# Finer hi/lo splitting of the gate weight slabs during sparse attention, and an earlier start for the first feed-forward group's left operand

A Trainium2 kernel in raw Bass, reviewed for correctness before it was run.

## The reference

~~~python
import jax, jax.numpy as jnp
from jax import lax
import numpy as np
D_MODEL = 1024
BATCH = 1
SEQ = 512
DEPTH = 1
HEAD_DIM = 64
SB_HEADS = 8
SA_HEADS = 8
SA_KV_HEADS = 2
IDX_HEADS = 8
IDX_DIM = 32
TOPK_MAX = 256
Q_BLOCK = 128
D_FF = 4 * D_MODEL
EPS = 1e-6
SB_W = SB_HEADS * HEAD_DIM
SA_QW = SA_HEADS * HEAD_DIM
SA_KVW = SA_KV_HEADS * HEAD_DIM
IDX_QW = IDX_HEADS * IDX_DIM
SPLIT_SIZES = (SB_W, SB_W, SB_W, SA_QW, SA_KVW, SA_KVW, IDX_QW, IDX_DIM, IDX_HEADS, D_MODEL, D_MODEL)
PROJ_W = SB_W * 3 + SA_QW + 2 * SA_KVW + IDX_QW + IDX_DIM + IDX_HEADS + 2 * D_MODEL
kernel_name = "hybrid_stickbreak_dsa_gated_block"
def _rmsnorm(x, g):
    xf = x.astype(jnp.float32)
    xf = xf * lax.rsqrt(jnp.mean(xf * xf, axis=-1, keepdims=True) + EPS)
    return (xf * g.astype(jnp.float32)).astype(x.dtype)
def _split_cols(p):
    offs = np.cumsum(SPLIT_SIZES)[:-1].tolist()
    return jnp.split(p, offs, axis=-1)
def _stick_breaking(q, k, v):
    B, S, H, D = q.shape
    nblk = S // Q_BLOCK
    scale = D ** -0.5
    key_pos = jnp.arange(S)
    def block(i):
        qb = lax.dynamic_slice_in_dim(q, i * Q_BLOCK, Q_BLOCK, axis=1)
        z = jnp.einsum('bthd,bshd->bhts', qb, k,
                       preferred_element_type=jnp.float32) * scale
        qpos = i * Q_BLOCK + jnp.arange(Q_BLOCK)
        causal = key_pos[None, :] < qpos[:, None]
        log_beta = jax.nn.log_sigmoid(z)
        log_1mb = jnp.where(causal, jax.nn.log_sigmoid(-z), 0.0)
        later = lax.cumsum(log_1mb, axis=3, reverse=True) - log_1mb
        attn = jnp.where(causal, jnp.exp(log_beta + later), 0.0)
        return jnp.einsum('bhts,bshd->bthd', attn.astype(v.dtype), v)
    out = lax.map(block, jnp.arange(nblk))
    return out.transpose(1, 0, 2, 3, 4).reshape(B, S, H * D)
def _gather_rows(a, idx):
    return jax.vmap(lambda ab, ib: ab[ib])(a, idx)
def _dsa_attention(q, k, v, q_idx, k_idx, w_idx, slopes, top_k):
    B, S, Hq, D = q.shape
    Hkv = k.shape[2]
    G = Hq // Hkv
    Hi, Di = q_idx.shape[2], q_idx.shape[3]
    nblk = S // Q_BLOCK
    key_pos = jnp.arange(S)
    slopes_g = slopes.reshape(Hkv, G)
    def block(i):
        start = i * Q_BLOCK
        qpos = start + jnp.arange(Q_BLOCK)
        qb = lax.dynamic_slice_in_dim(q, start, Q_BLOCK, axis=1)
        qib = lax.dynamic_slice_in_dim(q_idx, start, Q_BLOCK, axis=1)
        wb = lax.dynamic_slice_in_dim(w_idx, start, Q_BLOCK, axis=1)
        rel = jnp.einsum('bthd,bsd->bths', qib, k_idx,
                         preferred_element_type=jnp.float32) * (Di ** -0.5)
        score = jnp.einsum('bth,bths->bts', wb.astype(jnp.float32), jax.nn.relu(rel))
        score = jnp.where(key_pos[None, None, :] <= qpos[None, :, None], score, -jnp.inf)
        _, idx = lax.top_k(score, top_k)
        valid = idx <= qpos[None, :, None]
        k_sel = _gather_rows(k, idx)
        v_sel = _gather_rows(v, idx)
        qg = qb.reshape(B, Q_BLOCK, Hkv, G, D)
        s = jnp.einsum('btgrd,btkgd->btgrk', qg, k_sel,
                       preferred_element_type=jnp.float32) * (D ** -0.5)
        dist = (qpos[None, :, None] - idx).astype(jnp.float32)
        s = s - slopes_g[None, None, :, :, None] * dist[:, :, None, None, :]
        s = jnp.where(valid[:, :, None, None, :], s, -jnp.inf)
        p = jax.nn.softmax(s, axis=-1)
        o = jnp.einsum('btgrk,btkgd->btgrd', p.astype(v.dtype), v_sel)
        return o.reshape(B, Q_BLOCK, Hq * D)
    out = lax.map(block, jnp.arange(nblk))
    return out.transpose(1, 0, 2, 3).reshape(B, S, Hq * D)
def setup_inputs(seed: int = 0) -> dict:
    key = jax.random.key(seed)
    ks = jax.random.split(key, 16)
    L = DEPTH
    def nrm(k, shape, fan_in):
        return jax.random.normal(k, shape, jnp.float32) * (fan_in ** -0.5)
    def gain(k, shape):
        return 1.0 + 0.02 * jax.random.normal(k, shape, jnp.float32)
    return {
        "x": jax.random.normal(ks[0], (BATCH, SEQ, D_MODEL), jnp.float32),
        "norm_mix": gain(ks[1], (L, D_MODEL)),
        "w_in": nrm(ks[2], (L, D_MODEL, PROJ_W), D_MODEL),
        "q_norm_sb": gain(ks[3], (L, HEAD_DIM)),
        "k_norm_sb": gain(ks[4], (L, HEAD_DIM)),
        "q_norm_sa": gain(ks[5], (L, HEAD_DIM)),
        "k_norm_sa": gain(ks[6], (L, HEAD_DIM)),
        "w_branch_sb": nrm(ks[7], (L, SB_W, D_MODEL), SB_W),
        "w_branch_sa": nrm(ks[8], (L, SA_QW, D_MODEL), SA_QW),
        "w_out": nrm(ks[9], (L, D_MODEL, D_MODEL), D_MODEL),
        "norm_mlp": gain(ks[10], (L, D_MODEL)),
        "w_ff1": nrm(ks[11], (L, D_MODEL, D_FF), D_MODEL),
        "w_ff2": nrm(ks[12], (L, D_FF, D_MODEL), D_FF),
    }
def reference(x, norm_mix, w_in, q_norm_sb, k_norm_sb, q_norm_sa, k_norm_sa,
              w_branch_sb, w_branch_sa, w_out, norm_mlp, w_ff1, w_ff2):
    B, S, _ = x.shape
    top_k = min(TOPK_MAX, S // 4)
    slopes = jnp.exp2(-8.0 * jnp.arange(1, SA_HEADS + 1, dtype=jnp.float32) / SA_HEADS)
    for l in range(DEPTH):
        h = _rmsnorm(x, norm_mix[l])
        proj = h @ w_in[l]
        (q_sb, k_sb, v_sb, q_sa, k_sa, v_sa,
         q_ix, k_ix, w_ix, g_sb, g_sa) = _split_cols(proj)
        q_sb = _rmsnorm(q_sb.reshape(B, S, SB_HEADS, HEAD_DIM), q_norm_sb[l])
        k_sb = _rmsnorm(k_sb.reshape(B, S, SB_HEADS, HEAD_DIM), k_norm_sb[l])
        v_sb = v_sb.reshape(B, S, SB_HEADS, HEAD_DIM)
        o_sb = _stick_breaking(q_sb, k_sb, v_sb)
        q_sa = _rmsnorm(q_sa.reshape(B, S, SA_HEADS, HEAD_DIM), q_norm_sa[l])
        k_sa = _rmsnorm(k_sa.reshape(B, S, SA_KV_HEADS, HEAD_DIM), k_norm_sa[l])
        v_sa = v_sa.reshape(B, S, SA_KV_HEADS, HEAD_DIM)
        q_ix = q_ix.reshape(B, S, IDX_HEADS, IDX_DIM)
        w_ix = w_ix * (IDX_HEADS ** -0.5)
        o_sa = _dsa_attention(q_sa, k_sa, v_sa, q_ix, k_ix, w_ix, slopes, top_k)
        merged = (jax.nn.sigmoid(g_sb) * (o_sb @ w_branch_sb[l])
                  + jax.nn.sigmoid(g_sa) * (o_sa @ w_branch_sa[l]))
        x = x + merged @ w_out[l]
        h2 = _rmsnorm(x, norm_mlp[l])
        x = x + jnp.square(jax.nn.relu(h2 @ w_ff1[l])) @ w_ff2[l]
    return x
_drawn_inputs = setup_inputs
def setup_inputs(seed=0):
    import zlib
    import numpy as np
    out = dict(_drawn_inputs(seed))
    spreads = {}
    factors = {'q_norm_sb': 8.0, 'k_norm_sb': 8.0, 'q_norm_sa': 8.0, 'k_norm_sa': 8.0, 'norm_mlp': 3.367}
    for name, (base, spread) in spreads.items():
        noise = np.random.default_rng([zlib.crc32(name.encode()), seed]).standard_normal(out[name].shape)
        drawn = base * np.exp(spread * noise) if base else spread * noise
        out[name] = __import__('jax').numpy.asarray(drawn.astype(out[name].dtype))
    for name, factor in factors.items():
        out[name] = (out[name] * factor).astype(out[name].dtype)
    return out
~~~

## The kernel before

This version passed the check below.

Parts that the change does not touch are left out, as marked.

~~~python
from contextlib import ExitStack
import concourse.bass as bass
from concourse import mybir
ALU = mybir.AluOpType
ACT = mybir.ActivationFunctionType
AX = mybir.AxisListType
F32 = mybir.dt.float32
F32R = mybir.dt.float32r
I32 = mybir.dt.int32
BF16 = mybir.dt.bfloat16
P = 128
S = 512
D = 1024
FF = 4 * D
TB = S // P
KD = D // P
HD = 64
SBH = 8
SAH, SAKV = 8, 2
GQ = SAH // SAKV
IXH, IXD = 8, 32
TOPK = min(256, S // 4)
EPS = 1e-6
MASKED = -1e30
TAKEN = -3e38
C_QSB, C_KSB, C_VSB, C_QSA, C_KVI = 0, 512, 1024, 1536, 2048
C_KW = 2560
C_GATE = 2600
RAW, CUT, SLAB = 4, 2, 2048
GROUPS = [C_KVI, C_QSB, C_KSB, C_QSA, C_VSB]
KVI, QSB, KSB, QSA, VSB = range(5)
SL_PROJ = 0
SL_GATE = SL_PROJ + 2 * len(GROUPS)
SL_BR = SL_GATE + 8
SL_OUT = SL_BR + 4
SL_FF = SL_OUT + 4
FG = 8
A11, S2, A12, S1, S4, S3, A22 = range(7)
HI = [A11, A12, S1, S2, S3, S4, A22]
PE_TURN = {FG - 2: [A11, S2, A12, S1, S3, S4, A22], FG - 1: [A11, S2, S1, A12, S3, S4, A22]}
LEFT_TURN = {FG - 1: [A11, A12, S2, S1, S3, S4, A22]}
RIGHT_TURN = {FG - 1: PE_TURN[FG - 1]}
def place(turns, g, q):
    return turns[g].index(q) if isinstance(g, int) and g in turns else q
OUT_PARTS = [(A12, 0, 0), (A12, 1, 0), (S3, 0, 0), (S3, 1, 0), (S4, 0, 0), (S4, 1, 0), (A22, 0, 0),
             (A22, 1, 0), (A22, 1, 1)]
PART = {A12: (0, 0), S1: (2, 1), S4: (0, 1), S3: (2, 1), A22: (2, 0)}
ZCOL = [0, 512, 1024, 896]
ZW = 1280
WARM = (1, 2)
def block_kernel(nc, x, norm_mix, w_in, q_norm_sb, k_norm_sb, q_norm_sa, k_norm_sa,
                 w_branch_sb, w_branch_sa, w_out, norm_mlp, w_ff1, w_ff2, out):
    ctx = ExitStack()
    with ctx:
        def sb(name, shape, dt, where=ctx):
            return where.enter_context(nc.sbuf_tensor(name, shape, dt))
        def sem(name):
            return ctx.enter_context(nc.semaphore(name))
# ... lines 59 to 124 left out
        SQ = 8
# ... lines 126 to 147 left out
        def home_at(g, q):
            return late_home[g, q] if isinstance(g, int) and (g, q) in late_home else home[q]
        tok = [slot(0), slot(1)]
        kw_sb = slot(6)
# ... lines 152 to 164 left out
        MOFF = [0, 128, 384, 768]
# ... lines 166 to 172 left out
        pT = [kv_sb[:, j].rearrange("p a b -> p (a b)").rearrange("p (g i r t) -> p g i r t", g=SAKV, i=4, r=2)
              for j in range(2)]
        ps = ctx.enter_context(nc.psum_tensor("ps", [P, 8 * S], F32))
        def bank(j, a=0, b=S):
            return ps[:, j * S + a:j * S + b]
        x_in = [sem(f"x_in{j}") for j in range(TB)]
        x2_in = [sem(f"x2_in{j}") for j in range(TB)]
        mix_row_in = sem("mix_row_in")
        one_row_made = sem("one_row_made")
        mix_spread = sem("mix_spread")
        mlp_gain_in = sem("mlp_gain_in")
        gains_in = sem("gains_in")
        half_in = [sem(f"half_in{j}") for j in range(2)]
        half_hi = sem("half_hi")
        half_cut = sem("half_cut")
        kw_in = sem("kw_in")
        raw_in = [sem(f"raw_in{j}") for j in range(RAW)]
        hi_done = sem("hi_done")
        lo_done = sem("lo_done")
        half_done = sem("half_done")
        pool_self = sem("pool_self")
        dve_self = sem("dve_self")
        act_self = sem("act_self")
        ident_done = sem("ident_done")
        const_made = sem("const_made")
        const_cut = sem("const_cut")
        dist_done = sem("dist_done")
        mask0 = sem("mask0")
        gain_t = sem("gain_t")
        gain_ready = sem("gain_ready")
        kw_hi_done = sem("kw_hi_done")
        kw_cut = sem("kw_cut")
        row_sq = sem("row_sq")
        half_sq = sem("half_sq")
        row_ready = sem("row_ready")
        row_scaled = sem("row_scaled")
        nt_done = sem("nt_done")
# ... lines 210 to 267 left out
        f1_relu = sem("f1_relu")
        f1_sq = sem("f1_sq")
        s_made = sem("s_made")
        l_hi = sem("l_hi")
# ... lines 272 to 284 left out
        def slab_source(i):
            if i < SL_GATE:
                g, half = divmod(i - SL_PROJ, 2)
                return [(0, P, 4, rows(win, half * 512, 4, GROUPS[g], 512))]
            if i < SL_BR:
                return [(0, P, 8, rows(win, 0, 8, C_GATE + 256 * (i - SL_GATE), 256))]
            if i < SL_OUT:
                q = i - SL_BR
# ... lines 293 to 302 left out
        def slab_used(i):
            if i < SL_GATE:
                g, half = divmod(i - SL_PROJ, 2)
                return (proj_done, 4 * g + 4) if half or g == 0 else (half_done, g)
            if i < SL_BR:
                return gate_done, 2 * (i - SL_GATE) + 2
            if i < SL_OUT:
                return br_done, 4 * (i - SL_BR) + 4
            n, half = divmod(i - SL_OUT, 2)
            return (wo_done, 4 * n + 4) if half or n == 1 else (half_done, len(GROUPS))
        def ff_arrived(j, g):
            return raw_in[(SL_FF + j) % RAW], 16 * g + slab_arrived(SL_FF - RAW + j)[1] + 16
        def ff_slab(n, half):
            if isinstance(n, int) and n == 0 and half == 0:
                return cut3_hi[:, :], cut3_lo[:, :]
            return cut_hi[:, half, :], cut_lo[:, half, :]
        def prod_end(g, q):
            return 14 * g + 2 * place(PE_TURN, g, q) + 2
        def cut_slot(i, part, k, nk):
            w = SLAB // nk
            return part[:, i % CUT, k * w:(k + 1) * w]
        def act_cut(i, part=0, parts=1):
            if part == 0:
                nc.scalar.wait_ge(*slab_arrived(i))
                if i >= CUT:
                    nc.scalar.wait_ge(*slab_used(i - CUT))
            w = SLAB // parts
            cut = nc.scalar.activation(cut_slot(i, cut_hi, part, parts), raw[:, i % RAW, part * w:(part + 1) * w], ACT.Copy)
            if part == parts - 1:
                cut.then_inc(hi_done, 1)
        def dve_cut(i, part=0, parts=1):
            nc.vector.wait_ge(hi_done, i + 1)
            w = SLAB // parts
            cut = nc.vector.tensor_tensor(cut_slot(i, cut_lo, part, parts), raw[:, i % RAW, part * w:(part + 1) * w],
                                          cut_slot(i, cut_hi, part, parts).bitcast(F32), ALU.subtract)
            if part == parts - 1:
                cut.then_inc(lo_done, 1)
        def stationary_weights(i, k, nk, col, dst, rhs_hi, rhs_lo, start, stop):
            w_hi = cut_slot(i, cut_hi, k, nk)[:, col:col + P]
            w_lo = cut_slot(i, cut_lo, k, nk)[:, col:col + P]
            nc.tensor.matmul(dst, w_hi, rhs_hi, start=start, stop=False)
            nc.tensor.matmul(dst, w_hi, rhs_lo, start=False, stop=False)
            return nc.tensor.matmul(dst, w_lo, rhs_hi, start=False, stop=stop)
        def moving_weights(i, k, dst, l_hi, l_lo, start, stop):
            w_hi, w_lo = cut_slot(i, cut_hi, k, 4), cut_slot(i, cut_lo, k, 4)
            nc.tensor.matmul(dst, l_hi, w_hi, start=start, stop=False)
            nc.tensor.matmul(dst, l_hi, w_lo, start=False, stop=False)
            return nc.tensor.matmul(dst, l_lo, w_hi, start=False, stop=stop)
        def proj_bank(g, m):
            return (0, 1, 6, 7)[m] if g == VSB else m
        def gate_bank(f):
            return 6 if f == 0 or f >= 8 and f % 2 else 7
        def score_bank(n):
            b, r = divmod(n // 2, GQ)
# ... lines 357 to 363 left out
        def _(sp):
# ... lines 365 to 382 left out
            for m in range(2, TB):
                sp.dma_start(x_tok[:, m, :], x_d[m * P:(m + 1) * P, :]).then_inc(x_in[m], 16)
            for j, g in enumerate((q_norm_sb, k_norm_sb, q_norm_sa, k_norm_sa)):
                sp.dma_start(gain_rows[j:j + 1, :].rearrange("o (a b) -> o a b", b=HD),
                             g.unsqueeze(1).to_broadcast([1, 2, HD])).then_inc(gains_in, 16)
# ... lines 388 to 450 left out
        def _(pool):
# ... lines 452 to 480 left out
            for g in range(4):
                nh = 2 if g == KVI else 8
                for m in range(TB):
                    if g == KSB and m != 2:
                        b = (1, 2, None, 3)[m]
                        pool.wait_ge(score_done, 8 * b)
                        diag = topmask[b][:, b * P:(b + 1) * P]
# ... lines 488 to 503 left out
            for n in range(32):
                b, w = n // 8, (n // 8 + 1) * P
                bias = sa_bias[n % 4][:, 0:w]
                if n == 4:
                    for i in range(SL_GATE + 2, SL_GATE + 5):
                        pool.wait_ge(hi_done, i + 1)
                        pool.wait_ge(lo_done, i)
                        pool.tensor_tensor(cut_lo[:, i % CUT, :], raw[:, i % RAW, :], cut_hi[:, i % CUT, :].bitcast(F32),
# ... lines 512 to 514 left out
                if n % 8 == 0:
                    if b:
                        pool.wait_ge(mask_ready, b)
                    link(pool.tensor_scalar(bias, dist[:, (3 - b) * P:S], -0.5, None, ALU.mult))
                    pool.tensor_tensor(bias, bias, topmask[b], ALU.add).then_inc(bias_done, 1)
                else:
                    pool.wait_ge(bias_done, n)
                    pool.tensor_scalar(bias, sa_bias[(n - 1) % 4][:, 0:w], 2.0 ** (sa_head(n - 1) - sa_head(n)), None,
                                       ALU.mult).then_inc(bias_done, 1)
            for f in range(8):
                pool.wait_ge(br_out, 8 * (f // 4) + 4 + f % 4 + 1)
                pool.tensor_tensor(gates[:, f, :], gates[:, f, :], gates[:, 8 + f, :], ALU.add).then_inc(mg_sum, 1)
            for m in range(TB):
                rows_rsqrt(TB + m)
            def left_low(g, q):
                pool.wait_ge(l_hi, 7 * g + HI.index(q) + 1)
                return pool.tensor_tensor(left_lo[:, q], left[q], left_hi[:, q].bitcast(F32), ALU.subtract).then_inc(l_lo, 1)
            def left_parts(g, first=False):
                if not first:
                    pool.wait_ge(l_lo, 7 * g)
                    pool.wait_ge(s_made, 4 * g)
                pool.wait_ge(f1_sq, 4 * g + 4)
                pool.tensor_tensor(sum_of[S1], h21, h22, ALU.add).then_inc(s_made, 1)
                left_low(g, A11)
                pool.wait_ge(s_made, 4 * g + 1)
                pool.tensor_tensor(sum_of[S2], sum_of[S1], h11, ALU.subtract).then_inc(s_made, 1)
                left_low(g, S2)
                pool.tensor_tensor(sum_of[S3], h11, h21, ALU.subtract).then_inc(s_made, 1)
                pool.wait_ge(s_made, 4 * g + 2)
                pool.tensor_tensor(sum_of[S4], h12, sum_of[S2], ALU.subtract).then_inc(s_made, 1)
                for q in (A12, S1, S4, S3, A22):
                    left_low(g, q)
            left_parts(0, first=True)
            with pool.Fori(1, FG - 1) as g:
                left_parts(g)
            def left_parts_last(g):
                pool.wait_ge(l_lo, 7 * g)
                pool.wait_ge(s_made, 4 * g)
                pool.wait_ge(f1_sq, 4 * g + 3)
                left_low(g, A11)
                pool.tensor_tensor(sum_of[S3], h11, h21, ALU.subtract).then_inc(s_made, 1)
                pool.wait_ge(f1_sq, 4 * g + 4)
                pool.tensor_tensor(sum_of[S1], h21, h22, ALU.add).then_inc(s_made, 1)
                pool.wait_ge(s_made, 4 * g + 2)
                pool.tensor_tensor(sum_of[S2], sum_of[S1], h11, ALU.subtract).then_inc(s_made, 1)
                left_low(g, A12)
                left_low(g, S2)
                left_low(g, S1)
                pool.wait_ge(s_made, 4 * g + 3)
                pool.tensor_tensor(sum_of[S4], h12, sum_of[S2], ALU.subtract).then_inc(s_made, 1)
                for q in (S3, S4, A22):
                    left_low(g, q)
            left_parts_last(FG - 1)
            for v, q in enumerate((S4, A22)):
                m, n = PART[q]
                for t in range(2):
# ... lines 571 to 574 left out
        def _(act):
            A = nc.scalar.activation
# ... lines 577 to 592 left out
            for m in range(TB):
# ... lines 594 to 596 left out
                if m == 0:
# ... lines 598 to 600 left out
                    norm_hi(0, a_hi)
                elif m == 1:
                    norm_square(1, x_tok[:, 1, :], slot(SQ, 2))
                    norm_hi(1, a_hi)
                    act.wait_ge(raw_in[0], 16)
                    act_cut(0, 1, 2)
                    act_half(1)
                    act.wait_ge(raw_in[1], 16)
                    act_cut(1, 1, 2)
                    norm_hi(2, a_hi)
                    norm_hi(3, a_hi)
# ... lines 612 to 641 left out
            def index_start():
# ... lines 643 to 646 left out
                A(q_stack[:, 0:4, :], q_in[:, 0:4, :], ACT.Copy).then_inc(ix_ready, 1)
            def index_relus(part, cut=None):
                for u in range(4 * part, 4 * part + 4):
                    w = (u // 8 + 2) * P
# ... lines 651 to 653 left out
                    A(rel[u % 2][:, 0:w], bank(6 + u % 2, 0, w), ACT.Relu, scale=IXD ** -0.5).then_inc(relu_done, 1)
                    if cut is not None:
                        act_cut(cut, u % 4, 4)
            for g in range(5):
                if g == KVI:
# ... lines 659 to 667 left out
                if g == KVI:
                    act_half(2)
                    act_cut(2, 1, 2)
                elif g != KSB:
                    act_cut(2 * g + 2)
                if g < 4:
                    for m in range(3 if g == KVI else 0, TB):
                        if g == KSB:
                            index_relus(2 + m, 2 * g + 2 if m == 1 else None)
                        square(4 * g + m)
                if g == KVI:
# ... lines 679 to 682 left out
                if g < VSB:
                    act_cut(2 * g + 3)
            def zset(h):
                return ps[:, 3 * (h % 2) * S:3 * (h % 2) * S + ZW]
# ... lines 687 to 708 left out
            for c in range(SBH // 2):
                if c:
                    act_cut(SL_GATE + 1 + c)
                decay(2 * c)
                log_of_decay(2 * c)
# ... lines 714 to 717 left out
                if c == 0:
                    act_cut(SL_GATE + 1)
                    gate_out(0)
                if c:
# ... lines 722 to 726 left out
            for n in range(32 + 2):
# ... lines 728 to 734 left out
                    b, u = q // 8, q // 4
                    act.wait_ge(pt_done, q + 1)
                    if q == 0:
                        act.wait_ge(av_done, 4)
                    if u >= 2:
                        act.wait_ge(pv_done, u - 1)
                    A(pT[u % 2][:, q % 2, 0:b + 1, q % 4 // 2, :],
                      bank(2 + q % 2, 0, (b + 1) * P).rearrange("p (a b) -> p a b", b=P), ACT.Copy).then_inc(pt_out, 1)
                    if q % 4 == 0 and q:
                        if q == 28:
                            act.wait_ge(s_done, 32)
                        gate_out(7 + q // 4)
                if n == 3:
                    A(ks_hi, k_sa[:, :], ACT.Copy).then_inc(split_hi, 1)
                if n in (6, 7):
                    b = n - 4
                    A(qs_hi[b], qT_sa[:, :, b * P:(b + 1) * P], ACT.Copy).then_inc(split_hi, 1)
                if n % 8 in (2, 4) and n < 32:
                    act_cut(SL_GATE + 5 + n // 8, n % 8 // 2 - 1, 2)
                if n % 4 == 1 and n < 32:
                    gate_sigmoid(n // 4)
                if n % 4 == 3 and n >= 7:
                    gate_sigmoid(7 + n // 4)
            act.wait_ge(pv_done, 8)
            act.wait_ge(pt_out, 32)
            act.wait_ge(osb_out, 4)
            for c in range(8):
                if c == 4:
                    act.wait_ge(osa_out, 8)
                A(b_hi[:, c, :], (oT_sb if c < 4 else qT_sa)[:, c % 4, :], ACT.Copy).then_inc(o_hi, 1)
            gate_out(15)
            gate_sigmoid(15)
            act_cut(SL_BR + 1)
            for q in range(4):
                if q < 4:
                    act_cut(SL_BR + 2 + q)
                if q % 2:
                    for j in range(4):
                        f = 4 * (q // 2) + j
                        act.wait_ge(mg_sum, f + 1)
                        A(a_hi[:, f, :], gates[:, f, :], ACT.Copy).then_inc(mg_hi, 1)
            act_cut(SL_OUT + 2)
            act_cut(SL_OUT + 3)
            def f_high(n, half):
                act.wait_ge(*ff_arrived(half, n))
# ... lines 780 to 791 left out
                norm_square(TB + m, xres[:, m, :], slot(14, 2))
                if m >= 1:
                    norm_hi(8 + 2 * (m - 1), b_hi)
                    norm_hi(9 + 2 * (m - 1), b_hi)
            f_high_part(1).then_inc(f_hi, 1)
            norm_hi(14, b_hi)
            norm_hi(15, b_hi)
            def ff1_bank(c, first):
                return bank(2) if first and c == 2 else bank(6 + c % 2)
            def relu(n, c, first=False):
                act.wait_ge(f1_done, 4 * n + c + 1)
                if not first:
                    act.wait_ge(s_made, 4 * (n - 1) + (3 if c % 2 == 0 else 4))
                    act.wait_ge(l_lo, 7 * (n - 1) + (1 if c % 2 == 0 else 7))
                A(hid[:, c, :], ff1_bank(c, first), ACT.Relu).then_inc(f1_relu, 1)
            def left_high(n, q, first=False):
                last = isinstance(n, int) and n == FG - 1
                if q in (A11, A12, A22):
                    act.wait_ge(f1_sq, 4 * n + (3 if last and q == A11 else 4))
                else:
                    act.wait_ge(s_made, 4 * n + (last_made if last else q_made)[q])
                if not first:
                    act.wait_ge(prod_done, prod_end(n - 1, q))
                A(left_hi[:, q], left[q], ACT.Copy).then_inc(l_hi, 1)
            q_made = {S1: 1, S2: 2, S3: 3, S4: 4}
            last_made = {S3: 1, S1: 2, S2: 3, S4: 4}
            t_turn = {S1: 1, S3: 2, S2: 3, A22: 4}
            home_of = {A11: (-1, S1), S2: (-1, A22), A12: (-1, S3), S1: (0, A11), S4: (0, S2), S3: (0, A12), A22: (0, S4)}
            def right_high(g, q, first=False):
                if q in (A11, A12, S4):
                    act.wait_ge(*ff_arrived(2 if q == A11 else 3, g))
                else:
                    act.wait_ge(t_made, 4 * g + t_turn[q])
                if first and q in (A11, A12):
                    act.wait_ge(f1_done, 2)
                elif isinstance(g, int) and (g, q) in ((FG - 2, A22), (FG - 1, A11)):
                    act.wait_ge(f1_done, 4 * (FG - 1) + 2)
                elif isinstance(g, int) and (g, q) in ((FG - 1, S1), (FG - 1, A12)):
                    act.wait_ge(f1_done, 4 * (FG - 1) + 4)
                elif isinstance(g, int) and g == FG - 1:
                    act.wait_ge(prod_done, prod_end(FG - 2, {S2: S1, S3: S3, S4: S4, A22: A22}[q]))
                elif not (first and q == S2):
                    back, user = home_of[q]
                    act.wait_ge(prod_done, prod_end(g + back, user))
                A(home_at(g, q)[0], right[q], ACT.Copy).then_inc(r_hi, 1)
            relu(0, 0, first=True)
            relu(0, 1, first=True)
            f_high(1, 0)
            relu(0, 2, first=True)
            right_high(0, A11, first=True)
            relu(0, 3, first=True)
            left_high(0, A11, first=True)
            def act_round(g, first=False):
                right_high(g, S2, first)
                for q in (A12, S1, S2):
                    left_high(g, q, first)
                right_high(g, A12, first)
                act.wait_ge(f1_done, 4 * g + 4)
                f_high(g + 1, 1)
                relu(g + 1, 0)
                for q in (S3, S4, A22):
                    left_high(g, q, first)
                right_high(g, S1)
                right_high(g, S4)
                relu(g + 1, 1)
            def act_round_end(g):
                act.wait_ge(f1_done, 4 * (g + 1) + 2)
                f_high(g + 2, 0)
                right_high(g, S3)
                relu(g + 1, 2)
                right_high(g, A22)
                right_high(g + 1, A11)
                relu(g + 1, 3)
                left_high(g + 1, A11)
            def act_last_end(g):
                right_high(g, S3)
                right_high(g, A22)
                right_high(g + 1, A11)
                relu(g + 1, 2)
                left_high(g + 1, A11)
                right_high(g + 1, S2)
                relu(g + 1, 3)
                right_high(g + 1, S1)
                left_high(g + 1, A12)
                right_high(g + 1, A12)
                left_high(g + 1, S1)
                right_high(g + 1, S3)
                left_high(g + 1, S2)
                left_high(g + 1, S3)
                right_high(g + 1, S4)
                left_high(g + 1, S4)
                left_high(g + 1, A22)
                right_high(g + 1, A22)
            act_round(0, first=True)
# ... lines 886 to 890 left out
            act_last_end(FG - 2)
        @block.vector
        def _(dve):
            count = [0]
# ... lines 895 to 898 left out
            V = nc.vector
# ... lines 900 to 916 left out
            def norm_lo(u, hi, lo):
                m, hf = divmod(u % 8, 2)
                at = (slice(None), slice(4 * hf, 4 * hf + 4), slice(m * P, (m + 1) * P))
                dve.wait_ge(nt_hi, u + 1)
                V.tensor_tensor(lo[at], bank(4 + u % 2).rearrange("p (a b) -> p a b", a=4), hi[at].bitcast(F32),
# ... lines 922 to 934 left out
            norm_scale(1, x_tok[:, 1, :], x_tok[:, 1, :], mix_gain)
            dve_cut(0, 1, 2)
            dve_half(1)
            dve_cut(1, 1, 2)
            for m in range(2, TB):
                norm_lo(2 * m - 2, a_hi, a_lo)
# ... lines 941 to 956 left out
            steps = topk_steps()
            def topk(n):
                for _ in range(n):
                    next(steps, None)
            def head_sums(n):
                g, m = divmod(n, TB)
# ... lines 963 to 968 left out
            def head_scaled(n):
# ... lines 970 to 983 left out
                else:
                    V.tensor_tensor(tok[n % 2][:, 0:nh * HD].rearrange("p (h d) -> p h d", d=HD),
                                    bank(m, 0, nh * HD).rearrange("p (h d) -> p h d", d=HD),
                                    r.unsqueeze(2).to_broadcast([P, nh, HD]), ALU.mult).then_inc(proj_out, 1)
            def index_scores(part, cut=None):
                for u in range(4 * part, 4 * part + 4):
                    b, h = u // 8 + 1, u % 8
                    dve.wait_ge(relu_done, u + 1)
                    src, wgt = rel[u % 2][:, 0:(b + 1) * P], w_tok[:, b, h:h + 1]
                    if h == 0:
                        V.tensor_scalar(topmask[b], src, wgt, None, ALU.mult).then_inc(score_done, 1)
                    else:
                        dve.wait_ge(score_done, u)
                        V.scalar_tensor_tensor(out=topmask[b], in0=src, scalar=wgt, in1=topmask[b],
                                               op0=ALU.mult, op1=ALU.add).then_inc(score_done, 1)
                    if cut is not None:
                        dve_cut(cut, u % 4, 4)
            for g in range(5):
                if g == KVI:
# ... lines 1003 to 1007 left out
                if g == QSB:
                    for m in range(TB):
# ... lines 1010 to 1013 left out
                        if m == 1:
                            dve_cut(2 * KVI + 3)
                if g == KSB:
                    dve.wait_ge(w_ready, 1)
                    index_scores(0, 2 * QSB + 3)
                    index_scores(1)
                if g == KVI:
                    dve_half(2)
                    dve_cut(2, 1, 2)
                elif g != KSB:
                    dve_cut(2 * g + 2)
                if g < 4:
                    if g == KVI:
# ... lines 1027 to 1031 left out
                    if g == KSB:
                        for m in range(TB):
                            index_scores(2 + m, 2 * g + 2 if m == 2 else None)
                            if m < 3:
                                head_sums(4 * g + m)
                            if m in (1, 2):
                                head_scaled(4 * g + m - 1)
                    for m in range(2 if g in (KVI, KSB) else 0, TB):
                        if g in (QSB, QSA) or m == 3:
                            head_sums(4 * g + m)
                        if g == QSB and m == 3:
# ... lines 1043 to 1045 left out
                        if g >= KSB:
                            topk(2 if g == QSA else 1)
                        head_scaled(4 * g + m)
                else:
                    for m in range(TB):
                        dve.wait_ge(proj_done, 16 + m + 1)
                        V.tensor_copy(v_sb[:, m, :], bank(proj_bank(VSB, m))).then_inc(proj_out, 1)
                        topk((1, 1, 4, 0)[m])
                if g in (KSB, QSA):
                    dve_cut(2 * g + 3)
                if g in (KSB, QSA):
                    topk(4)
            def zset(h):
                return ps[:, 3 * (h % 2) * S:3 * (h % 2) * S + ZW]
# ... lines 1060 to 1086 left out
                                       accum_out=snmax[:, j:j + 1]).then_inc(smax_done, 1)
            def pair_out(c):
                dve.wait_ge(av_done, c + 1)
                V.tensor_copy(oT_sb[:, c, :], bank(6)).then_inc(osb_out, 1)
            for c in range(SBH // 2):
                softplus(2 * c)
                softplus_cut(2 * c)
                softplus(2 * c + 1)
                topk(1 if c == 0 else 0)
                softplus_cut(2 * c + 1)
                if c == 0:
                    dve_cut(SL_GATE + 1)
                if c:
                    pair_out(c - 1)
                if c == 3:
                    sa_logits(0)
                    sa_logits(1)
                topk((7, 7, 6, 0)[c])
            for n in range(2, 32 + 2):
                if n == 4:
                    pair_out(3)
                q = n - 2
                w, j = (q // 8 + 1) * P, q % 4
                dve.wait_ge(p_done, q + 1)
                link(V.reciprocal(rcp_l[:, j:j + 1], sum_p[:, j:j + 1]))
                V.tensor_scalar(sa_s[j][:, 0:w], sa_s[j][:, 0:w], rcp_l[:, j:j + 1], None, ALU.mult).then_inc(pn_done, 1)
                if n < 32:
                    sa_logits(n)
                topk(1 if n in (8, 11, 12, 16, 17) else 0 if n < 20 else 60)
                if n in (5, 7) or n % 8 in (5, 6) and 8 < n < 32:
                    if n == 5:
                        dve.wait_ge(lo_done, SL_GATE + 5)
                    dve_cut(SL_GATE + 5 + n // 8, int(n % 8 > 5), 2)
                if n == 4:
                    dve.wait_ge(split_hi, 1)
                    V.tensor_tensor(ks_lo, k_sa[:, :], ks_hi.bitcast(F32), ALU.subtract).then_inc(split_lo, 1)
                if n in (7, 9):
                    b = (n - 3) // 2
                    dve.wait_ge(split_hi, b)
                    V.tensor_tensor(qs_lo[b], qT_sa[:, :, b * P:(b + 1) * P], qs_hi[b].bitcast(F32),
                                    ALU.subtract).then_inc(split_lo, 1)
                if n >= 8 and n % 4 == 0:
                    sa_values_out(n // 4 - 2)
            sa_values_out(7)
            for c in range(8):
                dve.wait_ge(o_hi, c + 1)
                V.tensor_tensor(b_lo[:, c, :], (oT_sb if c < 4 else qT_sa)[:, c % 4, :],
                                b_hi[:, c, :].bitcast(F32), ALU.subtract).then_inc(o_cut, 1)
            dve_cut(SL_BR + 1)
            for q in range(4):
                dve_cut(SL_BR + 2 + q)
                dve.wait_ge(*((gsb_ready, 8) if q % 2 == 0 else (gsa_ready, 4 * (q // 2) + 4)))
                for j in range(4):
# ... lines 1140 to 1148 left out
            def add_to_x(n, m):
                part = xres[:, m, n * 512:(n + 1) * 512]
                return V.tensor_tensor(part, bank(m), part, ALU.add)
            dve_cut(SL_OUT + 2)
            for m in range(TB):
                dve.wait_ge(x2_in[m], 16)
                dve.wait_ge(wo_done, m + 1)
                add_to_x(0, m).then_inc(wo_out, 1)
            dve_cut(SL_OUT + 3)
            def f_low(n, half):
                dve.wait_ge(f_hi, 2 * n + half + 1)
# ... lines 1160 to 1193 left out
            def square(n, c, first=False):
                dve.wait_ge(f1_relu, 4 * n + c + 1)
                V.scalar_tensor_tensor(out=hid[:, c, :], in0=ff1_bank(c, first), scalar=0.0, in1=hid[:, c, :],
                                       op0=ALU.max, op1=ALU.mult).then_inc(f1_sq, 1)
            def right_low(g, q):
                dve.wait_ge(r_hi, 7 * g + place(RIGHT_TURN, g, q) + 1)
                hi, lo = home_at(g, q)
                V.tensor_tensor(lo, right[q], hi.bitcast(F32), ALU.subtract).then_inc(r_lo, 1)
            def t1_made(g, first=False):
                if not first:
                    dve.wait_ge(r_lo, 7 * (g - 1) + 6)
                    dve.wait_ge(t_made, 4 * (g - 1) + 4)
# ... lines 1206 to 1213 left out
            def t2_made(g, first=False):
                if not first:
                    dve.wait_ge(r_lo, 7 * (g - 1) + 7)
                dve.wait_ge(t_made, 4 * g + 1)
# ... lines 1218 to 1222 left out
            BANK = {A11: 0, A12: 0, S2: 2, S3: 2, A22: 2, S1: 4, S4: 4}
            WROTE = {A11: (-1, S2), S2: (0, A11), A12: (-1, A12), S1: (-1, S3), S4: (-1, S4), S3: (0, S1), A22: (-1, A22)}
            def drain(g, q, first=False, last=False):
                back, wrote = WROTE[q]
                for t in range(2):
                    dve.wait_ge(prod_done, prod_end(g, q) - 1 + t)
                    if last and q == S1:
                        dve.wait_ge(z_added, t + 1)
                    elif last and q in (S4, A22):
                        dve.wait_ge(z_pool, (0 if q == S4 else 2) + t + 1)
                    elif not (first and back):
                        dve.wait_ge(drained, prod_end(g + back, wrote) - 1 + t)
                    src = bank(BANK[q] + t)
# ... lines 1236 to 1240 left out
                    else:
                        m, n = PART[q]
                        part = xres[:, m + t, n * 512:(n + 1) * 512]
                        if last and q == S3 and t == 1:
                            half = xres[:, 3, 256:512]
                            V.tensor_tensor(half, src[:, 256:512], half, ALU.add)
                        if last and q == A22 and t == 1:
                            V.tensor_tensor(part[:, 0:256], src[:, 0:256], part[:, 0:256], ALU.add).then_inc(drained, 1)
                            dve.wait_ge(prod_done, prod_end(g, q) + 1)
# ... lines 1250 to 1341 left out
        def _(pe):
            T = nc.tensor
# ... lines 1344 to 1365 left out
            def first_tile():
# ... lines 1367 to 1379 left out
                keep_warm(WARM[1])
                pe.wait_ge(hi_done, 1)
                for k in (2, 3):
                    part(0, k, a_hi, cut_hi)
# ... lines 1384 to 1390 left out
                for k in range(4):
                    if k == 2:
                        pe.wait_ge(hi_done, 2)
                    part(1, k, a_hi, cut_hi)
                    part(1, k, a_lo, cut_hi)
# ... lines 1396 to 1400 left out
                part(1, 3, a_hi, cut_lo, stop=True).then_inc(proj_done, 1)
            def project_part(g, half, m, between=None):
                for k in range(4):
                    kk, t = 4 * half + k, slice(m * P, (m + 1) * P)
# ... lines 1405 to 1472 left out
            for g in range(1, 5):
# ... lines 1474 to 1476 left out
                project(g, 1, g == KSB)
            def zt(h, i, t0=None):
                t0 = i if t0 is None else t0
                a = 3 * (h % 2) * S + ZCOL[i]
# ... lines 1481 to 1656 left out
            norm_turn(TB + 2, xn2[0])
            def ff1_part(n, c, a, b, into=None):
                w_hi, w_lo = ff_slab(n, c // 2)
                dst = bank(6 + c % 2 if into is None else into, a, b)
# ... lines 1661 to 1666 left out
            def ff1(n, c, a=0):
                if c % 2 == 0:
                    pe.wait_ge(f_lo, 2 * n + c // 2 + 1)
                pe.wait_ge(f1_sq, 4 * n + c - 1)
                ff1_part(n, c, a, S).then_inc(f1_done, 1)
            BANK = {A11: 0, A12: 0, S2: 2, S3: 2, A22: 2, S1: 4, S4: 4}
            BEFORE = {A11: (-1, A12), S2: (-1, A22), S1: (-1, S4), A12: (0, A11), S4: (0, S1), S3: (0, S2), A22: (0, S3)}
            def product(g, q, first=False, halves=False):
                hi, lo = home_at(g, q)
                pe.wait_ge(r_lo, 7 * g + place(RIGHT_TURN, g, q) + 1)
# ... lines 1677 to 1732 left out
_INS = ["x", "norm_mix", "w_in", "q_norm_sb", "k_norm_sb", "q_norm_sa", "k_norm_sa",
        "w_branch_sb", "w_branch_sa", "w_out", "norm_mlp", "w_ff1", "w_ff2"]
_OUTS = [((1, S, D), "float32")]
def kernel(**inputs):
# ... lines 1737 to 1742 left out
    for name in _INS:
        a = _np.ascontiguousarray(inputs[name])
        arrays[f"in_{name}_dram"] = a
        args.append(nc.dram_tensor(f"in_{name}_dram", a.shape, _mybir.dt.from_np(a.dtype), kind="ExternalInput").ap())
    for i, (shape, dtype) in enumerate(_OUTS):
        dt = _mybir.dt.from_np(_np.dtype(dtype))
        args.append(nc.dram_tensor(f"out_{i}_dram", shape, dt, kind="ExternalOutput").ap())
# ... lines 1750 to 1754 left out
~~~

## The change

The Vector engine's low-part cuts of the late gate slabs become quarters spread over consecutive attention steps. A new semaphore, `part_hi`, lets the first quarters start once the Scalar engine has written half a slab. One top-k step moves from n=12 to n=19 to even out the load. In the first feed-forward group, the high and low parts of A11 are made as soon as three hidden chunks are squared, so the first product can begin sooner.

~~~diff
--- before.py
+++ after.py
@@ -187,8 +187,9 @@
         half_cut = sem("half_cut")
         kw_in = sem("kw_in")
         raw_in = [sem(f"raw_in{j}") for j in range(RAW)]
         hi_done = sem("hi_done")
+        part_hi = sem("part_hi")
         lo_done = sem("lo_done")
         half_done = sem("half_done")
         pool_self = sem("pool_self")
         dve_self = sem("dve_self")
@@ -320,19 +321,24 @@
             return 14 * g + 2 * place(PE_TURN, g, q) + 2
         def cut_slot(i, part, k, nk):
             w = SLAB // nk
             return part[:, i % CUT, k * w:(k + 1) * w]
-        def act_cut(i, part=0, parts=1):
+        def act_cut(i, part=0, parts=1, first_half=False):
             if part == 0:
                 nc.scalar.wait_ge(*slab_arrived(i))
                 if i >= CUT:
                     nc.scalar.wait_ge(*slab_used(i - CUT))
             w = SLAB // parts
             cut = nc.scalar.activation(cut_slot(i, cut_hi, part, parts), raw[:, i % RAW, part * w:(part + 1) * w], ACT.Copy)
             if part == parts - 1:
                 cut.then_inc(hi_done, 1)
-        def dve_cut(i, part=0, parts=1):
-            nc.vector.wait_ge(hi_done, i + 1)
+            elif first_half:
+                cut.then_inc(part_hi, 1)
+        def dve_cut(i, part=0, parts=1, halves=None):
+            if halves is not None and 2 * part < parts:
+                nc.vector.wait_ge(part_hi, halves + 1)
+            else:
+                nc.vector.wait_ge(hi_done, i + 1)
             w = SLAB // parts
             cut = nc.vector.tensor_tensor(cut_slot(i, cut_lo, part, parts), raw[:, i % RAW, part * w:(part + 1) * w],
                                           cut_slot(i, cut_hi, part, parts).bitcast(F32), ALU.subtract)
             if part == parts - 1:
@@ -532,11 +538,14 @@
             def left_parts(g, first=False):
                 if not first:
                     pool.wait_ge(l_lo, 7 * g)
                     pool.wait_ge(s_made, 4 * g)
+                if first:
+                    left_low(g, A11)
                 pool.wait_ge(f1_sq, 4 * g + 4)
                 pool.tensor_tensor(sum_of[S1], h21, h22, ALU.add).then_inc(s_made, 1)
-                left_low(g, A11)
+                if not first:
+                    left_low(g, A11)
                 pool.wait_ge(s_made, 4 * g + 1)
                 pool.tensor_tensor(sum_of[S2], sum_of[S1], h11, ALU.subtract).then_inc(s_made, 1)
                 left_low(g, S2)
                 pool.tensor_tensor(sum_of[S3], h11, h21, ALU.subtract).then_inc(s_made, 1)
@@ -749,9 +758,9 @@
                 if n in (6, 7):
                     b = n - 4
                     A(qs_hi[b], qT_sa[:, :, b * P:(b + 1) * P], ACT.Copy).then_inc(split_hi, 1)
                 if n % 8 in (2, 4) and n < 32:
-                    act_cut(SL_GATE + 5 + n // 8, n % 8 // 2 - 1, 2)
+                    act_cut(SL_GATE + 5 + n // 8, n % 8 // 2 - 1, 2, first_half=True)
                 if n % 4 == 1 and n < 32:
                     gate_sigmoid(n // 4)
                 if n % 4 == 3 and n >= 7:
                     gate_sigmoid(7 + n // 4)
@@ -806,9 +815,9 @@
                 A(hid[:, c, :], ff1_bank(c, first), ACT.Relu).then_inc(f1_relu, 1)
             def left_high(n, q, first=False):
                 last = isinstance(n, int) and n == FG - 1
                 if q in (A11, A12, A22):
-                    act.wait_ge(f1_sq, 4 * n + (3 if last and q == A11 else 4))
+                    act.wait_ge(f1_sq, 4 * n + (3 if (first or last) and q == A11 else 4))
                 else:
                     act.wait_ge(s_made, 4 * n + (last_made if last else q_made)[q])
                 if not first:
                     act.wait_ge(prod_done, prod_end(n - 1, q))
@@ -838,10 +847,10 @@
             relu(0, 1, first=True)
             f_high(1, 0)
             relu(0, 2, first=True)
             right_high(0, A11, first=True)
+            left_high(0, A11, first=True)
             relu(0, 3, first=True)
-            left_high(0, A11, first=True)
             def act_round(g, first=False):
                 right_high(g, S2, first)
                 for q in (A12, S1, S2):
                     left_high(g, q, first)
@@ -1101,8 +1110,9 @@
                 if c == 3:
                     sa_logits(0)
                     sa_logits(1)
                 topk((7, 7, 6, 0)[c])
+            QUARTERS = {a + k: (h, k) for h, a in enumerate((5, 12, 20)) for k in range(4)}
             for n in range(2, 32 + 2):
                 if n == 4:
                     pair_out(3)
                 q = n - 2
@@ -1111,13 +1121,16 @@
                 link(V.reciprocal(rcp_l[:, j:j + 1], sum_p[:, j:j + 1]))
                 V.tensor_scalar(sa_s[j][:, 0:w], sa_s[j][:, 0:w], rcp_l[:, j:j + 1], None, ALU.mult).then_inc(pn_done, 1)
                 if n < 32:
                     sa_logits(n)
-                topk(1 if n in (8, 11, 12, 16, 17) else 0 if n < 20 else 60)
-                if n in (5, 7) or n % 8 in (5, 6) and 8 < n < 32:
+                topk(1 if n in (8, 11, 16, 17, 19) else 0 if n < 20 else 60)
+                if n in QUARTERS:
+                    h, part = QUARTERS[n]
                     if n == 5:
                         dve.wait_ge(lo_done, SL_GATE + 5)
-                    dve_cut(SL_GATE + 5 + n // 8, int(n % 8 > 5), 2)
+                    dve_cut(SL_GATE + 5 + h, part, 4, halves=h)
+                elif n in (29, 30):
+                    dve_cut(SL_GATE + 8, n - 29, 2, halves=3)
                 if n == 4:
                     dve.wait_ge(split_hi, 1)
                     V.tensor_tensor(ks_lo, k_sa[:, :], ks_hi.bitcast(F32), ALU.subtract).then_inc(split_lo, 1)
                 if n in (7, 9):
~~~

## The check

The check is the build for the chip, then a run in the instruction-level simulator with its race detector on. The run must end, and the outputs must be finite and agree with the reference within bounds. The ways it can end:

A. it passes
B. a data race: two accesses to the same memory (SBUF, PSUM or DRAM) that nothing orders, a PSUM bank conflict among them
C. a semaphore race: a wait that different increments can meet, or an increment or clear that is not ordered with a wait and can change what the wait sees
D. deadlock or hang: instructions wait on each other for ever, whether the build finds the cycle, the simulator stops, or the run times out
E. NaN or inf turns up in an output or on the way
F. wrong values: finite, but they differ from the reference by more than the check allows
G. a read of memory that was never written or still holds another tile's data, or an access out of bounds
H. the build refuses the kernel: no space, an operand or instruction that the hardware rules do not allow, or a check of the builder such as low-precision accumulation
I. the chip stops the program with an error

## The review, before the run

**`part_hi` counts.** `act_cut(..., first_half=True)` runs at n = 2, 4, 10, 12, 18, 20, 26, 28. Part 0 falls at 2, 10, 18, 26 and raises `part_hi` to 1..4 for slabs SL_GATE+5..+8. Part 1 still raises `hi_done`. Only the Scalar engine increments `part_hi`, in program order, so a wait for `halves + 1` names exactly one slab.

**Ranges.** With `parts=4`, `2 * part < parts` holds for parts 0 and 1, columns 0..1023, which is what the Scalar half wrote. Parts 2 and 3 wait on `hi_done`. With `parts=2`, only part 0 takes the short wait. All 2048 columns are covered, and `lo_done` rises once per slab, on the last part.

**Reuse of `cut_lo`, `cut_hi`, `raw`.** Part 0 on the Scalar engine waits on `slab_arrived(i)` and `slab_used(i - CUT)` before the write that raises `part_hi`. The Vector engine therefore inherits both the DMA arrival and PE's release of the slot, as it did through `hi_done`. At n=5 it still waits `lo_done, SL_GATE + 5`, so Pool's cuts of +2..+4 come first and `lo_done` keeps its order.

**Deadlock from earlier waits.** Vector n=12 now needs Scalar n=10, whose cut needs `gate_done` 10. Before, Vector n=13 needed `p_done` 12, from Scalar n=11, which already lay behind that cut. The only Vector work between the two points is `sa_values_out(1)`, and gate 9 should not need it: it precedes the value products that use later `pt_out` counts. The same argument covers n=20. At 7/8, 14/15 and 22/23 the `hi_done` waits need Scalar n=4, 12 and 20, all earlier.

**Deadlock from later `lo_done`.** Slabs +5, +6, +7 finish at Vector n=8, 15, 23 instead of 7, 14, 22. The Scalar engine evacuates gates 8, 9, 10, ... at n=6, 10, 14, ..., one every four steps. If PE keeps that spacing, gates 10, 12, 14 start no earlier than steps 8, 16, 24, after the logits the Vector engine needs. PE's gate loop is not shown, so this is the place that deserves the least trust.

**Top-k.** Steps before the loop: KSB 2+4, QSA 8+4, VSB 6, then 1+20, which makes 45. The old loop had made 48 when `sa_logits(16)` ran and the new one 47; both make 50 before n=20, where `topk(60)` drains the rest. Sixteen rounds of eight plus a mask step would put mask 2 near step 34, so Pool's `mask_ready` wait at n=16 is met. Mask 3 is complete at n=20, before n=24. The generator body is not shown, but an order that put mask 2 exactly at step 48 is unlikely.

**A11 in group 0.** `relu` lets even chunks be overwritten after S1..S3 are made and A11's low part is done, so h11 and h21 live in chunks 0 and 2. `f1_sq` ≥ 3 therefore covers h11, as the last group already relies on. Pool's `left_low(0, A11)` waits `l_hi` ≥ 1 and inherits that order through the Scalar engine. Chunk 3, still being written, is disjoint.

**Cycle check there.** `relu(0, 3)` now sits behind `f1_sq` ≥ 3. Chunk 2's square needs only `relu(0, 2)`, issued earlier. `ff1(0, 3)` needs `f1_sq` ≥ 2. There is no cycle.

**Order of counts.** `l_hi` still begins with A11 and `l_lo` still runs A11, S2, A12, and so on. Later groups keep their Pool order.

**PSUM.** An earlier A11 product writes banks 0 and 1. Bank 2 holds group 0's chunk 2 until it is squared. The S2 product that overwrites it depends on S1 and S2, hence on `f1_sq` ≥ 4. `ff1(1, 0)` in bank 6 waits `f1_sq` ≥ 3, and bank 6 held only chunk 0.

**Aliasing.** `left_hi` and `left_lo` for A11 are now written after `f1_done` ≥ 3 instead of 4. PE's remaining `ff1(0, 3)` reads the normalised activations and cut half 1, both of which live through later groups, so neither can share those bytes.

**Numerics and build.** The arithmetic is identical. One more semaphore should fit in the core's 256.

Chances: A 86%, B 4%, C 1%, D 6%, E 0.5%, F 1%, G 0.5%, H 0.5%, I 0.5%.

Forecast: A

## The result

The version passed the check. It also gave the right result on a Trainium2 chip.

## An earlier try

An earlier version of this change failed with a data race:

~~~text
RaceCondition: Single-core race (core 0)
READ(raw) without proper synchronization with prior op WRITE(raw) that updates raw_in0 to 80, but this READ only waited on raw_in0 >= 64. The prior op is SDMA packets on HWDGE queue of SP (qSPDynamicHW) engines 0,1,2,3,4,5,6,7,8,9,10,11,12,13,14,15 (#47 on engine 0).
Prior Instruction I-115 :  SP DMACopy wait:S[lo_done]>=13 out=[dt.float32@raw_set:[[8192, 128], [256, 8], [1, 256]]] in=[dt.float32@in_w_in_dram_set+4136:[[4648, 128], [594944, 8], [1, 256]]] queue=qSPDynamicHW mode=Copy oob_is_err=True cce_op=AluOpType.bypass single_packet=False ant_dge_precooked=True  update:S[raw_in0]+=16
Current Instruction I-2275 : DVE TensorTensor wait:S[part_hi]>=2 out=[dt.float32r@cut_lo_set:[[4096, 128], [1, 512]]] in=[dt.float32@raw_set:[[8192, 128], [1, 512]], dt.float32@cut_hi_set:[[4096, 128], [1, 512]]] op=AluOpType.subtract 
~~~

From that version to this one:

~~~diff
--- before.py
+++ after.py
@@ -316,26 +316,29 @@
         def ff_slab(n, half):
             if isinstance(n, int) and n == 0 and half == 0:
                 return cut3_hi[:, :], cut3_lo[:, :]
             return cut_hi[:, half, :], cut_lo[:, half, :]
         def prod_end(g, q):
             return 14 * g + 2 * place(PE_TURN, g, q) + 2
         def cut_slot(i, part, k, nk):
             w = SLAB // nk
             return part[:, i % CUT, k * w:(k + 1) * w]
-        def act_cut(i, part=0, parts=1):
+        def act_cut(i, part=0, parts=1, first_half=False):
             if part == 0:
                 nc.scalar.wait_ge(*slab_arrived(i))
                 if i >= CUT:
                     nc.scalar.wait_ge(*slab_used(i - CUT))
             w = SLAB // parts
             cut = nc.scalar.activation(cut_slot(i, cut_hi, part, parts), raw[:, i % RAW, part * w:(part + 1) * w], ACT.Copy)
-            cut.then_inc(hi_done if part == parts - 1 else part_hi, 1)
+            if part == parts - 1:
+                cut.then_inc(hi_done, 1)
+            elif first_half:
+                cut.then_inc(part_hi, 1)
         def dve_cut(i, part=0, parts=1, halves=None):
             if halves is not None and 2 * part < parts:
                 nc.vector.wait_ge(part_hi, halves + 1)
             else:
                 nc.vector.wait_ge(hi_done, i + 1)
             w = SLAB // parts
             cut = nc.vector.tensor_tensor(cut_slot(i, cut_lo, part, parts), raw[:, i % RAW, part * w:(part + 1) * w],
                                           cut_slot(i, cut_hi, part, parts).bitcast(F32), ALU.subtract)
             if part == parts - 1:
@@ -750,19 +753,19 @@
                         if q == 28:
                             act.wait_ge(s_done, 32)
                         gate_out(7 + q // 4)
                 if n == 3:
                     A(ks_hi, k_sa[:, :], ACT.Copy).then_inc(split_hi, 1)
                 if n in (6, 7):
                     b = n - 4
                     A(qs_hi[b], qT_sa[:, :, b * P:(b + 1) * P], ACT.Copy).then_inc(split_hi, 1)
                 if n % 8 in (2, 4) and n < 32:
-                    act_cut(SL_GATE + 5 + n // 8, n % 8 // 2 - 1, 2)
+                    act_cut(SL_GATE + 5 + n // 8, n % 8 // 2 - 1, 2, first_half=True)
                 if n % 4 == 1 and n < 32:
                     gate_sigmoid(n // 4)
                 if n % 4 == 3 and n >= 7:
                     gate_sigmoid(7 + n // 4)
             act.wait_ge(pv_done, 8)
             act.wait_ge(pt_out, 32)
             act.wait_ge(osb_out, 4)
             for c in range(8):
                 if c == 4:
~~~

## Which parts matter

Each of these was run through the same check:

- the change without its part at lines 753 to 810 (from `act_cut(SL_GATE + 5 + n // 8, n % 8 // 2 - 1, 2)`) of the kernel before: deadlocked ("DeadlockException: Deadlock detected! / simulate(): machine quiescent with 20 timeline(s) still parked — deadlock: /   core 0 I-121: parked on SemWait { wait: SyncWait { sync_type: semaphore, id: 124, ant_name: Some("lo_done"), wait_mode: sem_ge_imm, wait_value: Some(16), wait_reg: None }, receive_overhead_ns: 0 }")

## Why

**`part_hi` names one slab per count.** Only the attention loop passes the flag, at `act_cut(SL_GATE + 5 + n // 8, n % 8 // 2 - 1, 2, first_half=True)`. Part 0 runs in Scalar's trips n = 2, 10, 18 and 26, so `part_hi` reaches 1, 2, 3, 4 for slabs 15, 16, 17, 18 (SL_GATE is 10). The Vector wait is `nc.vector.wait_ge(part_hi, halves + 1)` with `halves` 0 to 3, so each value names one slab.

**The slip is shown by the earlier try.** It wrote `cut.then_inc(hi_done if part == parts - 1 else part_hi, 1)`, which raised `part_hi` for every non-last part of any caller. `index_relus` calls `act_cut(cut, u % 4, 4)`. Its shown use in group KSB alone adds three counts before the attention loop, so waits for 1, 2 and 3 were already met.

The report matches. The Vector instruction waited for `part_hi` >= 2, which is slab 16, held in raw slot 16 % 4 = 0. That slab is the slot's fifth load (0, 4, 8, 12, 16), so `raw_in0` must reach 80. The read was ordered only behind 64, the count of slab 12. `elif first_half:` keeps the quarter callers out.

A likely reason why slab 15 was not the one reported is that at n = 5 `p_done` 4 already stands behind Scalar's cut at n = 2. At n = 12 `p_done` 11 does not stand behind the cut at n = 10. The line that raises `p_done` is left out, so this is inferred.

**The increment must exist.** The run without lines 753 to 810 removed the flag, and `part_hi` was then never raised. In code order, Scalar's half cut of slab 15 is in its trip 2. Vector's first quarter is in trip 5, and the last quarter, which raises `lo_done` to 16, is in trip 8. Vector therefore waits at n = 5 for a count that nobody gives.

The parked instruction waits for `lo_done` 16, which fits. I-115 loads slab 16 and waits for 13, so I-121 is probably a later slab load, though the message does not say so.

**Columns and reuse.** With four parts, `2 * part < parts` admits parts 0 and 1, columns 0 to 1023, which is Scalar's first half. Parts 2 and 3 wait for `hi_done`. Scalar's part 0 waits on `slab_arrived(i)` and `slab_used(i - CUT)` first, so the Vector engine inherits both. Letting part 2 take the short wait would have read columns that `part_hi` does not cover (not run).

**A11 in group 0.** In Scalar's order `left_high(0, A11, first=True)` now stands before `relu(0, 3, first=True)`. Vector's `square` of chunk 3 waits for that relu's `f1_relu`. The wait therefore had to drop to 3 through `(first or last) and q == A11`. With 4 kept, Scalar would wait for a count that its own later instruction must enable, which is a deadlock by the code. The left-out part also covered this line, but that run stuck earlier, so it does not show this separately. Pool's `left_low` waits for `l_hi` >= 1 and follows Scalar.

**Not settled.** The A11 part and the move of a top-k step from n = 12 to n = 19 were not run alone. The margin of Pool's `mask_ready` wait, and PE's gate spacing behind the later `lo_done`, rest on lines left out. The pass shows that this schedule completes with right values and no race reported, not how much margin it has.

## On a chip

The version also gave the right result on a Trainium2 chip, so a wrong ordering that shows on every chip run is excluded; no speed is shown. The early reads are ordered by semaphores in the code (`slab_arrived`, then `part_hi`). The Trainium skill's "DMA: Bandwidth & Descriptors" page says that data has landed for certain once a DMA's full increment has arrived. The earlier try's read of slab 16 stood behind 64, the full count of slab 12, and not behind slab 16's own load. It could have come out right by timing, so a clean chip run would not by itself have cleared it.

## The review in hindsight

The forecast was right. The deciding step was the count: part 0 "falls at 2, 10, 18, 26 and raises `part_hi` to 1..4", matched against `halves + 1`, together with the remark that Vector inherits `slab_arrived` through Scalar's part 0.

One sentence in that step gives too short a reason. The review says that "Only the Scalar engine increments `part_hi`, in program order, so a wait for `halves + 1` names exactly one slab." That does not follow from the engine alone. `index_relus` also calls `act_cut` with four parts on the Scalar engine, in program order, and in the earlier try it spoilt exactly this count. What closes the question is `elif first_half:` with its default of False. The review did count just the calls with `first_half=True`, but it did not name the other callers.

Its A11 cycle check was sound and covers the place where the old wait would have locked. It also rightly marked PE's gate loop as unseen. The shift of the `p_done` cover, which it used for deadlock, is also the likely reason why the earlier try raced at slab 16.

## What to carry to other kernels

When a shared helper gains a semaphore increment, list every caller and count what each adds before each wait; a few early counts turn an exact wait into one that is already met. When a consumer is moved to an earlier loop trip, check whether a different semaphore had been supplying its order until then. A new wait and the only increment that meets it belong together: with the increment removed, the run deadlocked.
